# A change to a kernel

A Trainium2 kernel in raw Bass. Each change is traced through the code before it is run; then its result is given, and at the end why.

## The inputs

From the reference program:

~~~python
D_MODEL = 1024
BATCH = 1
SEQ = 512
DEPTH = 1
MIX_WIDTH = D_MODEL
HEAD_DIM = 64
NSA_HEADS = 8
NSA_KV_GROUPS = 2
HEADS_PER_GROUP = NSA_HEADS // NSA_KV_GROUPS
NSA_WIDTH = NSA_HEADS * HEAD_DIM
KV_WIDTH = NSA_KV_GROUPS * HEAD_DIM
CONV_WIDTH = MIX_WIDTH - NSA_WIDTH
CONV_GROUPS = CONV_WIDTH // HEAD_DIM
CONV_K = 3
CMP_STRIDE = 16
CMP_BLOCK = 2 * CMP_STRIDE
CMP_HIDDEN = 128
SLC_BLOCK = 64
SLC_TOPK = 8
WINDOW = 256
Q_BLOCK = 64
FORCE_BONUS = 1.0e4
N_BUCKETS = 32
MAX_DISTANCE = 128
MEM_HEADS = 4
MEM_HEAD_DIM = 64
MEM_WIDTH = MEM_HEADS * MEM_HEAD_DIM
MEM_LEN = 256
FFN_HIDDEN = -(-8 * D_MODEL // (3 * 256)) * 256
RMS_EPS = 1e-6
NEG_INF = -1e30
IN_SIZES = (NSA_WIDTH,) + (KV_WIDTH,) * 6 + (3 * NSA_HEADS,) + (CONV_WIDTH,) * 3
IN_WIDTH = sum(IN_SIZES)
IN_SPLITS = tuple(int(s) for s in np.cumsum(IN_SIZES)[:-1])
CHUNK = 64
LEFT_CHUNKS = 8
A_HEADS = 8
A_HEAD_DIM = 64
A_WIDTH = A_HEADS * A_HEAD_DIM
REL_CLIP = 128
B_HEADS = 4
B_HEAD_DIM = 128
def setup_inputs(seed=0):
    out = dict(first_inputs(seed))
    for name, value in second_inputs(seed + 1).items():
        if name != "x":
            out[name + "_2"] = value
    return out
def setup_inputs(seed=0):
    import zlib
    import numpy as np
    out = dict(_drawn_inputs(seed))
    spreads = {}
    factors = {'b_ada_2': 6.157,
     'norm1_g_2': 8.0,
     'conv_w_2': 4.907,
     'conv_b_2': 64.0,
     'b_igate_2': 64.0,
     'b_fgate_2': 5.329,
     'rel_bias_2': 8.0,
     'mlstm_norm_g_2': 22.005,
     'norm2_g_2': 8.0,
     'final_g_2': 7.875}
    for name, (base, spread) in spreads.items():
        noise = np.random.default_rng([zlib.crc32(name.encode()), seed]).standard_normal(out[name].shape)
        drawn = base * np.exp(spread * noise) if base else spread * noise
        out[name] = __import__('jax').numpy.asarray(drawn.astype(out[name].dtype))
    for name, factor in factors.items():
        out[name] = (out[name] * factor).astype(out[name].dtype)
    return out
~~~

## The kernel

This version passes the check below. Parts that the changes do not touch are left out, as marked.

~~~python
from contextlib import ExitStack
import math
import numpy as np
import concourse.bass as bass
from concourse import mybir
F32 = mybir.dt.float32
F32R = mybir.dt.float32r
U32 = mybir.dt.uint32
ALU = mybir.AluOpType
ACT = mybir.ActivationFunctionType
AX = mybir.AxisListType
P = 128
T = 512
NT = T // P
D = 1024
KD = D // P
# ... lines 17 to 47 left out
def small_columns():
    at = 0
    for name, n in [("norm0", 8), ("norm1", 8), ("norm2", 8), ("norm3", 8), ("norm4", 8), ("norm5", 8),
# ... lines 51 to 76 left out
def padded(tiles):
    return np.pad(tiles, ((0, 0), (0, 0), (0, D - tiles.shape[2])))
def token_tiles(w):
    return w.reshape(4, 2, P, 512).transpose(0, 2, 1, 3).reshape(4, P, 1024)
def weight_stream(i):
# ... lines 82 to 86 left out
    for j in range(4):
        for c in (1816, 2328, 1304):
            out.append(tile_k(w_in[:, c + j * P:c + (j + 1) * P]))
            n = 3 * j + (1816, 2328, 1304).index(c) - 2
# ... lines 91 to 101 left out
    ada = i["w_ada_2"][0].reshape(KD, P, 6, D).transpose(2, 0, 1, 3).reshape(6 * KD, P, D)
    for m in range(KF):
        out += [wg[m:m + 1], wu[m:m + 1], ada[ADA_AT[m]:ADA_AT[m + 1]]]
    wd = tile_k(i["ffn_wd"][0])
    out.append(np.pad(wd, ((0, 0), (0, 0), (0, 256))).reshape(8, P, 3, 1024).transpose(0, 2, 1, 3).reshape(24, P, 1024))
    w2 = i["w_in_2"][0]
    out.append(tile_k(w2[:, 1536:2560]))
    gates = np.zeros((D, P), np.float32)
# ... lines 110 to 122 left out
    v = i["peer_v_2"][0].reshape(P, P, D).transpose(1, 0, 2)
    rows = i["peer_u_2"][0].reshape(P, P, D).transpose(1, 0, 2)
# ... lines 125 to 134 left out
def spread(table, index, keep):
    out = np.full((table.shape[0],) + index.shape, -BIG, np.float32)
    out[:, keep] = table[:, index[keep]]
# ... lines 138 to 149 left out
def smalls(i):
    a = {"norm%d" % n: cols(i["norms"][0, n]) for n in range(6)}
# ... lines 152 to 161 left out
def build(nc, weights, x_in, mem_in, smalls_in, consts_in, sel_in, win_in, cmp_in, band_in, out):
    ctx = ExitStack()
    with ctx:
        def sb(name, shape, dt=F32):
            return ctx.enter_context(nc.sbuf_tensor(name, shape, dt))
        def sem(name):
            return ctx.enter_context(nc.semaphore(name))
        gates_dram = nc.dram_tensor("gates_spread", (NB, P, TD, JB), F32, kind="Internal").ap()
        acts_dram = nc.dram_tensor("expert_acts", (NE, P, TD), F32, kind="Internal").ap()
        ring = sb("ring", [P, RING, D])
        xT = sb("xT", [P, KD, T])
        w_split = sb("weight_split", [P, 2, 2, D], F32R)
# ... lines 174 to 178 left out
        rms = sb("rms", [P, T])
        full = sb("full", [P, T])
        rstd = sb("rstd", [P, T])
# ... lines 182 to 236 left out
        yF = at(1024, 8, T)
        ff_split = split("hidden_layer_split", arena_base, 5120, 2, KF, T)
        qk2 = at(3500, 8, T)
        cv2 = at(7596, 8, T)
# ... lines 241 to 256 left out
        mrow = (rms, full)
# ... lines 258 to 269 left out
        keys = at(26176, 2, D)
# ... lines 271 to 285 left out
        gathered_rows = at(21056, GR, D)
# ... lines 287 to 294 left out
        peer_tok = at(0, NT, D)
        late_split = split("late_weight_split", h_base, 0, WS, 2, D)
        bank = [ctx.enter_context(nc.psum_tensor(f"bank{n}", [P, T], F32)) for n in range(6)]
        wide = ctx.enter_context(nc.psum_tensor("bank6_and_7", [P, 2 * T], F32))
# ... lines 299 to 304 left out
        def sm(name, k=0, n=1, rows=P):
            a = SMALL[name][0] + k
            return small[0:rows, a:a + n]
# ... lines 308 to 323 left out
        low_ready = sem("low_ready")
        bias_negated = sem("bias_negated")
        sq_ready = sem("square_ready")
        sq_summed = sem("square_summed")
        rms_ready = sem("rms_ready")
        normed = sem("normed")
        proj_done = sem("proj_done")
        evac_act = sem("evacuated_by_act")
        evac_dve = sem("evacuated_by_dve")
        act_chain = sem("act_chain")
        dve_chain = sem("dve_chain")
        logits_ready = sem("logits_ready")
        qk_done = sem("qk_done")
        prob_ready = sem("prob_ready")
        prob_turned = sem("prob_turned")
        probT_ready = sem("probT_ready")
        pv_done = sem("pv_done")
        head_out = sem("head_group_out")
        cmp_logits = sem("cmp_logits")
        cmp_shifted = sem("cmp_shifted")
        cmp_prob = sem("cmp_prob")
        cmp_valued = sem("cmp_valued")
        cmp_zeroed = sem("cmp_zeroed")
# ... lines 347 to 352 stand in the diff
        gates_sig = sem("gates_sigmoid")
        conv_ready = sem("conv_ready")
        cmp_hidden = sem("cmp_hidden")
        cmp_pe_ready = sem("cmp_pe_ready")
        cmp_gelu = sem("cmp_gelu")
        cmp_turned = sem("cmp_turned")
        cmp_turned_out = sem("cmp_turned_out")
        cmp_kv = sem("cmp_kv")
        cmp_done = sem("cmp_done")
        turned = sem("turned")
        mrow_out = sem("mrow_out")
        eps_set = sem("eps_set")
        x3_ready = sem("x3_ready")
        cond_ready = sem("cond_ready")
        ada_done = sem("ada_done")
        conv2_acc = sem("conv2_acc")
        conv2_ready = sem("conv2_ready")
        ones_ready = sem("ones_ready")
        rows_ln = sem("rows_ln")
        rows_m = sem("rows_m")
        rows_exp = sem("rows_exp")
        cols_done = sem("cols_done")
        cols_out = sem("cols_out")
# ... lines 376 to 421 left out
        PROJ = [("qk", "V" * 8, "0123"), ("conv", "V" * 12, "01"), ("vtok", "A" * 4, "2345"), ("w_out", "A" * 8, "01"),
                ("mk", "A" * 2, "01"), ("mv", "A" * 2, "23"), ("mq", "V" * 2, "01"), ("mo", "A" * 8, "01"),
                ("ffn", "VF" * KF, "01"), ("wd", "A" * 8, "01"),
                ("cv2", "A" * 8, "01"), ("if", "A", "01"), ("vb", "A" * 4, "2345"), ("va", "A" * 4, "2345"),
                ("og", "A" * 4, "67"), ("qk2", "A" * 8, "67"), ("branch", "AAVV" * KD, "0123"),
                ("w_out2", "V" * 8, "01"), ("pq", "A" * 16, "01")]
        last_tile = {"vtok": lambda n: 3, "mv": lambda n: 1, "mo": lambda n: n // 4, "wd": lambda n: 3 * n + 2,
                     "va": lambda n: 3, "vb": lambda n: 3, "branch": lambda n: n // 4 * 3 + (0, 1, 2, 2)[n % 4]}
        first, takers, bank_of, tile_of, tiles_ = {}, "", [], [], 0
        for name, who, banks in PROJ:
            first[name] = len(takers)
            takers += who
            bank_of += [int(banks[n % len(banks)]) for n in range(len(who))]
            tile_of += [tiles_ + last_tile.get(name, lambda n: n)(n) for n in range(len(who))]
            tiles_ = tile_of[-1] + 1
        assert tiles_ == KINDS.count("S")
        last_job = {tile: j for j, tile in enumerate(tile_of)}
        def taken(j):
            who = takers[j]
            if who == "F":
                return full_ready, full_base["ff"] + takers[:j + 1].count(who)
            return (evac_act if who == "A" else evac_dve), takers[:j + 1].count(who)
        NORMS = [8, 4, 8, 8, 8, 8, 8, 8, 8, 8, 8]
        norm_base = [sum(NORMS[:n]) for n in range(len(NORMS) + 1)]
        SPLITS = [(0, 8), (1, 4), (2, 8), (4, 8), ("om", 2), (6, 8), ("ff", KF), (8, 8), ("yb", 4),
                  ("ya", 4), ("y2", 8), (9, 8)]
        split_base, at_ = {}, 0
        for name, n in SPLITS:
            split_base[name] = at_
            at_ += n
        split_count = dict(SPLITS)
# ... lines 453 to 458 stand in the diff
            plain_norms.append(plain_norms[-1] + (0 if idx in split_base else NORMS[idx]))
        def splits_before(idx):
            later = [split_base[n] for n in split_base if not isinstance(n, str) and n >= idx]
            return min(later) if later else at_
        def square_sum_in(idx):
            return square_acc if idx == 3 else rms[:, :]
        def whole(n):
            return (rms if n % 2 == 0 else full)[:, :]
        U_WIN, U_SEL, U_MEM, U_BAND = 0, 32, 64, 80
        G_WIN, G_CMP, G_SEL, G_MEM, G_BAND, GROUPS = 0, 4, 8, 12, 16, 20
        S_BANK = (0, 1, 6, 7)
        def nsa_unit(i):
            return i // NH, (i % NH) // 2 + 4 * (i % 2)
        def win_blocks(i):
            return min(i // NH + 1, 3)
        def causal_blocks(i):
            return i // NH + 1
        def wait(eng, semaphore, value):
            if not isinstance(value, int) or value > 0:
                eng.wait_ge(semaphore, value)
        block = ctx.enter_context(nc.Block())
        n_tiles = weights.shape[0]
        BEFORE = n_tiles - 3 * NE - 2
        assert BEFORE == len(KINDS)
        def freed(n):
            kind = KINDS[n]
            return {"S": w_ready, "R": raw_used, "A": ada_used}[kind], KINDS[:n + 1].count(kind)
# ... lines 486 to 512 left out
        def _(sp):
            def load(n, slot):
                sp.dma_start(ring[:, slot, :], weights[n]).then_inc(tile_loaded[slot], 16)
            def load_x(k):
                sp.dma_start(xT[:, k, :], x_in[k]).then_inc(x_loaded[k], 16)
# ... lines 518 to 567 left out
            for k in range(KD):
                sp.wait_ge(normed, plain_norms[10] + k + 1)
# ... lines 570 to 572 left out
        def _(pool):
            flat_biases = [b.rearrange("p a b -> p (a b)")[:, n:n + D] for b in (bias_win, bias_sel)
                           for n in range(0, NH * b.shape[2], D)]
# ... lines 576 to 580 left out
            def add_square(idx, k):
                n = norm_base[idx] + k
                pool.wait_ge(sq_ready, n + 1)
                sum_ = square_sum_in(idx)
                if k > 1:
                    pool.wait_ge(sq_summed, n - 1)
                elif idx != 3:
                    pool.wait_ge(rms_ready, idx)
                    pool.wait_ge(low_ready, splits_before(idx))
                    pool.wait_ge(normed, plain_norms[idx])
                before = sq[:, (n - 1) % 2, :] if k == 1 else sum_
                nc.gpsimd.tensor_tensor(sum_, before, sq[:, n % 2, :], ALU.add).then_inc(sq_summed, 1)
            count = 0
            for n, kind in enumerate(KINDS):
                if kind != "S":
                    continue
                if count == 13:
                    pool.wait_ge(bias_loaded, 48)
                if 13 <= count < 13 + NEGATED:
                    negate(count - 13)
                count += 1
                pool.wait_ge(w_high, count)
                nc.gpsimd.tensor_tensor(w_split[:, (count - 1) % 2, 1, :], ring[:, n % RING, :],
                                        w_split[:, (count - 1) % 2, 0, :], ALU.subtract).then_inc(w_ready, 1)
                for idx, name in POOLED.items():
# ... lines 606 to 611 stand in the diff
                nc.gpsimd.tensor_tensor(w[:, 1, :], ring[:, (BEFORE + e) % RING, :], w[:, 0, :],
                                        ALU.subtract).then_inc(w_lo_ready, 1)
            expert_rows = weights.rearrange("n p d -> (n p) d")
            def gather(j):
                if j == 0:
                    pool.wait_ge(rows_ready, 1)
                wait(pool, gather_used, j - GR + 1)
                pick = row_at[:, j // PICKS, j % PICKS:j % PICKS + 1]
                nc.gpsimd.indirect_dma_start(gathered_rows[:, j % GR, :], None, expert_rows,
                                             bass.IndirectOffsetOnAxis(ap=pick, axis=0)).then_inc(gathered[j % GR], 16)
            issued = 0
            for e in range(2 * NE):
                if e < NE or e % 2 == 0:
                    split_low(e)
                while issued < 2 * PICKS and gather_after(issued) <= e:
                    gather(issued)
                    issued += 1
            assert issued == 2 * PICKS
        @block.scalar
        def _(act_e):
            a = nc.scalar
            def link(ins, n=[0]):
                n[0] += 1
                ins.then_inc(act_chain, 1)
                act_e.wait_ge(act_chain, n[0])
            act_e.dma_start(small[:, :], smalls_in).then_inc(consts_in_sem, 16)
            for k in range(0, KD, 2):
                act_e.dma_start(xT[:, k, :], x_in[k]).then_inc(x_loaded[k], 16)
                if k == 0:
                    act_e.dma_start(const[:, :], consts_in).then_inc(consts_in_sem, 16)
            def square(idx, k, src, free=T):
                n = norm_base[idx] + k
                if n >= 2:
                    act_e.wait_ge(sq_summed, n - 1)
                a.activation(sq[:, n % 2, 0:free], src(k), ACT.Square).then_inc(sq_ready, 1)
            def root(idx, width, free=T):
                act_e.wait_ge(sq_summed, norm_base[idx + 1])
                wait(act_e, normed, plain_norms[idx])
                wait(act_e, low_ready, splits_before(idx))
                a.activation(rms[:, 0:free], bank[7][:, 0:free], ACT.Sqrt, bias=eps[:, 0:1],
                             scale=1.0 / width).then_inc(rms_ready, 1)
            def norm(idx, src, width, free=T, ready=None):
                for k in range(NORMS[idx]):
                    if ready:
                        act_e.wait_ge(*ready(k))
                    square(idx, k, src, free)
                root(idx, width, free)
            def root_table():
                a.activation(tiny[:, :], eps[:, 0:1], ACT.Sqrt)
            def take_and_norm(idx, name, dst, between=None):
                for k in range(KD):
                    take(first[name] + k, dst[:, k, :])
                    if k == 0 and name == "wd":
                        act_e.wait_ge(ada_done, 6)
                    act_e.wait_ge(*taken(first[name] + k))
                    square(idx, k, lambda k: dst[:, k, :])
                    if between:
                        between(k)
                root(idx, D)
            def high(name, k, dst, free=T, shift=None):
# ... lines 672 to 676 left out
                a.activation(dst, whole(n)[:, 0:free], ACT.Copy).then_inc(high_ready, 1)
            def raw_high(idx, k, gain):
                a.activation(h_split[:, 0, k, :], xT[:, k, :], ACT.Copy, scale=gain(k)).then_inc(high_ready, 1)
# ... lines 680 to 682 left out
            split_tiles = [n for n, kind in enumerate(KINDS) if kind == "S"]
            w_count = [0]
            def weight_high(j, ahead=1):
                upto = tile_of[j] + 1
# ... lines 687 to 689 left out
            def cast_upto(upto):
                while w_count[0] < min(upto, len(split_tiles)):
# ... lines 692 to 699 left out
                    a.activation(w_split[:, s % 2, 0, :], ring[:, n % RING, :], ACT.Copy).then_inc(w_high, 1)
            def take(j, dst, func=ACT.Copy, scale=1.0, m=P, n=T, bias=0.0):
                weight_high(j)
                act_e.wait_ge(proj_done, j + 1)
                return a.activation(dst, bank[bank_of[j]][0:m, 0:n], func, scale=scale, bias=bias).then_inc(evac_act, 1)
            def exponential(u0, i, blocks, col):
                u, w = u0 + i, P * blocks(i)
                act_e.wait_ge(logits_ready, u + 1)
                a.activation(prob[:, u % 4, 0:w], prob[:, u % 4, 0:w], ACT.Exp, scale=-1.0,
                             bias=least[:, col(i):col(i) + 1],
                             accum_out=total[:, col(i):col(i) + 1]).then_inc(prob_ready, 1)
            def softmax(u0, units, blocks, col, after=None, begun=0):
                for pair in range(units // 2 + 1):
                    for half in range(2):
# ... lines 714 to 717 left out
                        if i >= 0:
# ... lines 719 to 722 left out
                            a.activation(probT[:, u % 2, 0:w], bank[2 + u % 2][:, 0:w],
                                         ACT.Copy).then_inc(probT_ready, 1)
# ... lines 725 to 728 left out
            for k in range(KD):
                act_e.wait_ge(x_loaded[k], 16)
                raw_high(0, k, lambda k: sm("norm0", k))
                square(0, k, lambda k: xT[:, k, :])
                if k in (1, 4):
                    weight_high(first["qk"] + k // 4, ahead=0)
            root(0, D)
# ... lines 736 to 753 left out
            a.activation(hid[:, 0, :, 0:NCMP], turned_hid[:, 0:2], ACT.Copy)
            a.activation(hid_four[:, :, :, 0:NCMP], turned_hid[:, 2:4].unsqueeze(2).to_broadcast([P, 2, 4, NCMP]),
                         ACT.Copy).then_inc(cmp_turned_out, 1)
            weight_high(j + 7)
            act_e.wait_ge(cmp_kv, 1)
            for g in range(2):
                rows_ = slice(g * HD, (g + 1) * HD)
                a.activation(kcmp_diag[rows_, g, 0:NCMP], bank[2][rows_, 0:NCMP], ACT.Copy).then_inc(cmp_done, 1)
            for n in range(4):
                rows_ = slice(32 * n, 32 * n + 32)
                a.activation(vcmp_diag[rows_, :, n, :], bank[2][rows_, 128:256].rearrange("p (g d) -> p g d", g=2),
                             ACT.Copy).then_inc(cmp_done, 1)
# ... lines 766 to 781 left out
            for t in range(NT):
                take(j + t, vtok[:, t, :], n=408, scale=rcol[:, t:t + 1])
# ... lines 784 to 787 left out
            for t in range(NT):
                act_e.wait_ge(cmp_shifted, t + 1)
                a.activation(prob[:, t, 0:256], prob[:, t, 0:256], ACT.Exp, scale=-1.0).then_inc(cmp_prob, 1)
            for t in range(NT):
# ... lines 792 to 795 left out
                a.activation(probT[:, t % 2, 0:256], bank[2 + t % 2][:, 0:256],
                             ACT.Copy).then_inc(cmp_turned_out, 1)
# ... lines 798 to 813 left out
            a.activation(o_mean[:, 1, :], o_mean[:, 0, :], ACT.Sqrt, bias=eps[:, 0:1],
                         scale=1.0 / 512).then_inc(o_rms, 1)
            act_e.dma_start(memT, mem_in.rearrange("k p m -> p k m")).then_inc(mem_loaded, 16)
            for c in range(4):
                act_e.wait_ge(o_turned, c + 1)
                a.activation(merged[:, 0, c, :], bank[(6, 7, 2, 3)[c]][:, :], ACT.Copy,
                             scale=sm("gn_nsa", c)).then_inc(o_high, 1)
            act_e.wait_ge(mem_loaded, 16)
            norm(2, lambda k: memT[:, k, :], D, NM)
# ... lines 823 to 829 left out
            take_and_norm(3, "w_out", yT, between=memory_highs)
            before_ = lambda k: act_e.wait_ge(normed, plain_norms[3] + k + 1)
# ... lines 832 to 834 left out
            def split_and_square(k):
                before_(k)
                raw_high(4, k, lambda k: sm("norm2", k))
                square(4, k, lambda k: xT[:, k, :])
# ... lines 839 to 843 left out
            for k in range(2, KD):
                split_and_square(k)
            root(4, D)
            weight_high(first["mo"])
            softmax(U_MEM, 16, lambda i: 2, lambda i: i)
            highs("om", om_split)
            root_table()
            take_and_norm(5, "mo", yT)
            weight_high(first["ffn"])
            for k in range(KD):
                act_e.wait_ge(normed, plain_norms[5] + k + 1)
                raw_high(6, k, lambda k: sm("norm4", k))
                square(6, k, lambda k: xT[:, k, :])
            root(6, D)
            a.activation(condT[:, :], sm("cond", 0, 8), ACT.Silu).then_inc(cond_ready, 1)
            for m in range(KF):
                j = first["ffn"] + 2 * m
                weight_high(j)
                act_e.wait_ge(*taken(j))
                a.activation(ff_gate[:, m % 2, :], ff_gate[:, m % 2, :], ACT.Silu).then_inc(ff_silu, 1)
                weight_high(j + 1)
                if m:
# ... lines 866 to 874 stand in the diff
                act_e.wait_ge(conv2_acc, k + 1)
                a.activation(cv2[:, k, :], conv_acc[:, k % 2, :], ACT.Silu,
                             bias=sm("conv_b2", k)).then_inc(conv2_ready, 1)
            for k in range(8):
                take(first["cv2"] + k, cv2[:, k, :])
                if k >= 2:
                    conv2_silu(k - 2)
            take(first["if"], row_i, ACT.Identity, m=BH, bias=sm("b_if", 0, 1, BH))
            cast_upto(tile_of[first["vb"]])
            conv2_silu(6)
            conv2_silu(7)
            act_e.wait_ge(ones_ready, 1)
            for t in range(NT):
                j = first["vb"] + t
                weight_high(j)
                act_e.wait_ge(proj_done, j + 1)
                a.activation(vb[:, t, :, 0:P], bank[bank_of[j]][:, :].rearrange("p (h d) -> p h d", h=BH),
                             ACT.Copy).then_inc(evac_act, 1)
            cast_upto(tile_of[first["vb"]] + 3)
            act_e.wait_ge(f_row, 1)
            link(a.activation(row_a, row_f, ACT.Abs))
            link(a.activation(row_a, row_a, ACT.Exp, scale=-1.0))
            a.activation(row_a, row_a, ACT.Ln, bias=eps[0:BH, 1:2]).then_inc(rows_ln, 1)
            for t in range(NT):
                take(first["va"] + t, va[:, t, :])
                if t == 0:
                    act_e.wait_ge(rows_m, 1)
                    a.activation(row_f, row_f, ACT.Exp, scale=-1.0).then_inc(rows_exp, 1)
            def take_mrow(h):
# ... lines 904 to 907 left out
                a.activation(mrow[h % 2][:, :], bank[4 + h % 2][:, :], ACT.Copy).then_inc(mrow_out, 1)
            def decay(i):
# ... lines 910 to 915 left out
                last = a.activation(wdec[:, i % 2, 0:P], wdiag[:, i % 2, :], ACT.Exp, scale=-1.0, bias=b_s)
                if w > P:
                    last = a.activation(wdec[:, i % 2, P:w], mrow[h % 2][:, (s + 1) * P:T], ACT.Exp,
                                        scale=-1.0, bias=b_s)
                last.then_inc(decay_ready, 1)
            for n in range(12):
                if n < 4:
                    take(first["og"] + n, sig_o[:, n, :])
                elif n < 11:
                    take(first["qk2"] + n - 4, qk2[:, n - 4, :], scale=QS if n < 8 else 1.0)
                if n == 0:
                    act_e.wait_ge(cols_done, 1)
                    a.activation(tcol[:, 0:32], bank[2][:, 0:32], ACT.Copy).then_inc(cols_out, 1)
# ... lines 929 to 938 left out
                if n == 9:
                    act_e.wait_ge(hb_sq, 1)
                    a.activation(den[:, 16:32], den[:, 0:16], ACT.Sqrt, bias=eps[:, 0:1],
                                 scale=1.0 / P).then_inc(hb_rms, 1)
# ... lines 943 to 966 left out
            for k in range(KD):
                weight_high(first["w_out2"] + k)
                act_e.wait_ge(*taken(first["w_out2"] + k))
                square(9, k, lambda k: xT[:, k, :])
            root(9, D)
            weight_high(first["pq"])
            highs(9, h_split, shift=lambda k: mod[:, 24 + k:25 + k])
            def take_scores(m):
                act_e.wait_ge(score_done, m + 1)
                a.activation(s_all[:, :, m, :], bank[2 + m % 4].rearrange("p (a b) -> p a b", a=NT),
                             ACT.Copy).then_inc(score_out, 1)
# ... lines 978 to 982 left out
            def split_high(e):
# ... lines 984 to 989 left out
                a.activation(split_of(e)[:, 0, :], ring[:, n % RING, :], ACT.Copy).then_inc(w_hi_ready, 1)
# ... lines 991 to 994 left out
            def stage_gates(n):
# ... lines 996 to 999 left out
                a.activation(
                    stage[:, half].rearrange("p b (t j) -> p b t j", t=GT)[:, :, 4 * q:4 * q + 4, :].rearrange(
                        "p b t j -> p t b j"),
                    bank[2 + n % 3][:, :].rearrange("p (t b j) -> p t b j", t=4, j=JB), ACT.Copy).then_inc(staged, 1)
# ... lines 1004 to 1008 left out
            act_e.wait_ge(w_used, KINDS.count("S"))
            split_high(0)
            split_high(1)
            def weighted_high(e):
# ... lines 1013 to 1015 left out
                a.activation(p_split[:, e % PS, 0, :], weighed[:, e % 2, :], ACT.Copy).then_inc(p_hi_ready, 1)
# ... lines 1017 to 1037 left out
            a.activation(peer_tok[:, 0, :], wide[:, :], ACT.Copy).then_inc(acc_copied, 1)
            for c in range(2):
# ... lines 1040 to 1043 left out
                for t in range(ND):
                    a.activation(peer_tok[:, 1 + t, c * T:(c + 1) * T], bank[OUT_BANK[c][t]][:, :],
                                 ACT.Copy).then_inc(peer_copied, 1)
            norm(10, lambda k: xT[:, k, :], D, ready=lambda k: (x3_ready, k + 1))
        @block.vector
        def _(dve):
            v = nc.vector
            chain = [0]
            def link(ins):
                chain[0] += 1
                ins.then_inc(dve_chain, 1)
                dve.wait_ge(dve_chain, chain[0])
# ... lines 1056 to 1064 left out
            def low(name, k, dst, free=T, shift=None):
                n = split_base[name] + k
                dve.wait_ge(high_ready, n + 1)
                if shift is not None:
                    v.scalar_tensor_tensor(out=dst(1), in0=whole(n)[:, 0:free], scalar=shift(k), in1=dst(0),
                                           op0=ALU.add, op1=ALU.subtract).then_inc(low_ready, 1)
# ... lines 1071 to 1078 left out
            def norm(idx, src, dst, gain, free=T, shift=None, add=False):
                dve.wait_ge(rms_ready, idx + 1)
                link(v.reciprocal(rstd[:, 0:free], rms[:, 0:free]))
                if idx in split_base:
                    def one(k, out_):
                        return v.scalar_tensor_tensor(out=out_, in0=src(k), scalar=gain(k), in1=rstd[:, 0:free],
                                                      op0=ALU.mult, op1=ALU.mult)
                    split_all(idx, one, dst, free, shift)
                    return
                for k in range(NORMS[idx]):
                    one = v.scalar_tensor_tensor(out=src(k) if add else dst(k), in0=src(k), scalar=gain(k),
                                                 in1=rstd[:, 0:free], op0=ALU.mult, op1=ALU.mult)
                    if add:
                        link(one)
                        v.tensor_tensor(dst(k), dst(k), src(k), ALU.add).then_inc(normed, 1)
                    else:
                        one.then_inc(normed, 1)
            def raw_low(idx, k, gain):
                dve.wait_ge(high_ready, split_base[idx] + k + 1)
                v.scalar_tensor_tensor(out=h_split[:, 1, k, :], in0=xT[:, k, :], scalar=gain(k), in1=h_split[:, 0, k, :],
                                       op0=ALU.mult, op1=ALU.subtract).then_inc(low_ready, 1)
            def late_rstd(idx):
                dve.wait_ge(rms_ready, idx + 1)
                link(v.reciprocal(rstd[:, :], rms[:, :]))
            def scaled(j, dst, scale=1.0):
                dve.wait_ge(proj_done, j + 1)
                v.scalar_tensor_tensor(out=dst, in0=bank[bank_of[j]][:, :], scalar=scale, in1=rstd[:, :],
                                       op0=ALU.mult, op1=ALU.mult).then_inc(evac_dve, 1)
            def add_and_split(idx, gain, late, late_gain):
                dve.wait_ge(rms_ready, idx + 1)
                link(v.reciprocal(rstd[:, :], rms[:, :]))
                for k in range(KD + 1):
                    if k < KD:
                        link(v.scalar_tensor_tensor(out=yT[:, k, :], in0=yT[:, k, :], scalar=gain(k), in1=rstd[:, :],
                                                    op0=ALU.mult, op1=ALU.mult))
                        v.tensor_tensor(xT[:, k, :], xT[:, k, :], yT[:, k, :], ALU.add).then_inc(normed, 1)
# ... lines 1115 to 1117 left out
            def leave(group, heads, col, where, gate=None, adds=None, scaled=False):
                o = bank[4 + group % 2][:, 0:heads * HD].rearrange("p (h d) -> p h d", h=heads)
                by = rrec[:, col:col + heads]
                if not scaled:
                    link(v.reciprocal(by, total[:, col:col + heads]))
# ... lines 1123 to 1135 left out
                v.tensor_tensor(where, where, part, ALU.add).then_inc(head_out, 1)
            def attend(u0, units, per, blocks, bias, col, done, after=None):
                for pair in range(units // 2 + 3):
                    for i in (2 * pair, 2 * pair + 1):
# ... lines 1140 to 1146 left out
                        if bias is None:
                            v.tensor_scalar(x, s, 0.0, 3.0e38, ALU.add, ALU.min,
                                            accum_out=least[:, col(i):col(i) + 1]).then_inc(logits_ready, 1)
                        else:
                            v.tensor_tensor_reduce(x, s, bias(i), 1.0, 3.0e38, ALU.add, ALU.min,
# ... lines 1152 to 1162 left out
            for k in range(KD):
                raw_low(0, k, lambda k: sm("norm0", k))
# ... lines 1165 to 1168 left out
            for kv in range(2):
                for half in range(2):
                    one = v.tensor_tensor(placed[:, 2 * kv + half, :].rearrange("p (n j) -> p n j", j=16),
                                          qk[:, 4 + kv, :].rearrange("p (n j) -> p n j", j=16),
                                          sm("pe", 16 * half, 16).unsqueeze(1).to_broadcast([P, 32, 16]), ALU.add)
# ... lines 1174 to 1176 left out
            for j in range(4):
# ... lines 1178 to 1183 left out
                link(v.tensor_scalar(y, cx, sm("conv_w", j), None, ALU.mult))
                for k in range(1, 3):
                    link(v.scalar_tensor_tensor(out=y[:, k:T], in0=cx[:, 0:T - k], scalar=sm("conv_w", 4 * k + j),
                                                in1=y[:, k:T], op0=ALU.mult, op1=ALU.add))
# ... lines 1188 to 1202 left out
            def conv_rstd(pair):
                if pair == 0:
                    dve.wait_ge(rms_ready, 2)
                    link(v.reciprocal(rstd[:, :], rms[:, :]))
            attend(U_WIN, 32, NH, win_blocks, win_bias, lambda i: i // NH * NH + nsa_unit(i)[1], window_out,
                   after=conv_rstd)
            for t in range(NT):
# ... lines 1210 to 1212 left out
                link(v.tensor_tensor(x, bank[S_BANK[t]][:, 0:256].rearrange("p (h n) -> p h n", h=NH),
                                     bias_cmp[:, :, t, :], ALU.add))
# ... lines 1215 to 1217 left out
            for t in range(NT):
                dve.wait_ge(cmp_prob, t + 1)
                link(v.tensor_reduce(total[:, 64 + NH * t:64 + NH * t + NH],
                                     prob[:, t, 0:256].rearrange("p (h n) -> p h n", h=NH), AX.X, ALU.add))
            link(v.reciprocal(rrec[:, 64:96], total[:, 64:96]))
# ... lines 1223 to 1229 left out
            def conv_value(k, out_):
                return v.scalar_tensor_tensor(out=out_, in0=conv[:, 3 * k, :], scalar=sm("gn_conv", k), in1=rstd[:, :],
# ... lines 1232 to 1241 left out
            link(v.reciprocal(o_mean[:, 0, :], o_mean[:, 1, :]))
# ... lines 1243 to 1245 left out
            for c in range(4):
                dve.wait_ge(o_high, c + 1)
                v.scalar_tensor_tensor(out=merged[:, 1, c, :], in0=bank[(6, 7, 2, 3)[c]][:, :],
                                       scalar=sm("gn_nsa", c), in1=merged[:, 0, c, :],
                                       op0=ALU.mult, op1=ALU.subtract).then_inc(o_low, 1)
            norm(2, lambda k: memT[:, k, :], lambda part, k: m_split[:, part, k, :], lambda k: sm("mem_norm", k), NM)
            add_and_split(3, lambda k: sm("norm1", k), 4, lambda k: sm("norm2", k))
# ... lines 1253 to 1262 left out
            add_and_split(5, lambda k: sm("norm3", k), 6, lambda k: sm("norm4", k))
            sums = sq[:, :, :].rearrange("p a b -> p (a b)")
            ada_at = [n for n, kind in enumerate(KINDS) if kind == "A"]
            def ada_tile(c):
# ... lines 1267 to 1269 left out
                if c == 0:
                    dve.wait_ge(cond_ready, 1)
                    dve.wait_ge(sq_summed, norm_base[7])
# ... lines 1273 to 1275 left out
                else:
                    dve.wait_ge(ada_used, c)
                    ins = v.scalar_tensor_tensor(out=sums, in0=w, scalar=condT[:, c % KD:c % KD + 1], in1=sums,
                                                 op0=ALU.mult, op1=ALU.add)
                ins.then_inc(ada_used, 1)
            def hidden_value(m, out_):
                j = first["ffn"] + 2 * m + 1
                dve.wait_ge(proj_done, j + 1)
                link(v.tensor_tensor(out_, bank[bank_of[j]][:, :], rstd[:, :], ALU.mult))
                dve.wait_ge(ff_silu, m + 1)
                return v.tensor_tensor(out_, out_, ff_gate[:, m % 2, :], ALU.mult)
            for m in range(KF):
                if m >= 2:
                    dve.wait_ge(full_ready, full_base["ff"] + m - 1)
                scaled(first["ffn"] + 2 * m, ff_gate[:, m % 2, :])
                for c in range(ADA_AT[m], ADA_AT[m + 1]):
                    ada_tile(c)
                value("ff", m, hidden_value)
                if m:
                    low("ff", m - 1, lambda part: ff_split[:, part, m - 1, :])
            low("ff", KF - 1, lambda part: ff_split[:, part, KF - 1, :])
            dve.wait_ge(ada_done, 6)
            link(v.tensor_tensor(mod[:, :], bank[6][:, 0:48], sm("b_ada", 0, 48), ALU.add))
            link(v.scalar_tensor_tensor(out=gmod[:, 0:8], in0=mod[:, 8:16], scalar=1.0, in1=sm("norm1_2", 0, 8),
# ... lines 1300 to 1306 stand in the diff
            dve.wait_ge(band_loaded, 16)
            flat_band = bias_band.rearrange("p a b -> p (a b)")
            link(v.tensor_scalar(flat_band, flat_band, -1.0, None, ALU.mult))
            for k in range(8):
                sem_, val = taken(first["cv2"] + k)
                dve.wait_ge(sem_, val)
                if k >= 2:
                    dve.wait_ge(conv2_ready, k - 1)
                y, u = conv_acc[:, k % 2, :], cv2[:, k, :]
                link(v.tensor_scalar(y, u, sm("conv_w2", 24 + k), None, ALU.mult))
                for d in range(1, 4):
                    one = v.scalar_tensor_tensor(out=y[:, d:T], in0=u[:, 0:T - d],
                                                 scalar=sm("conv_w2", 8 * (3 - d) + k), in1=y[:, d:T],
                                                 op0=ALU.mult, op1=ALU.add)
                    if d < 3:
                        link(one)
                    else:
                        one.then_inc(conv2_acc, 1)
            dve.wait_ge(proj_done, first["if"] + 1)
            link(v.tensor_copy(row_f, bank[bank_of[first["if"]]][32:32 + BH, :]))
            v.tensor_scalar(row_f, row_f, sm("b_if", 1, 1, BH), None, ALU.add).then_inc(f_row, 1)
            dve.wait_ge(rows_ln, 1)
            link(v.scalar_tensor_tensor(out=row_b, in0=row_f, scalar=0.0, in1=row_a, op0=ALU.min, op1=ALU.subtract))
            link(v.memset(row_f, 0.0))
            link(v.tensor_tensor_scan(row_a, row_b, row_f, 0.0, ALU.add, ALU.add))
            link(v.tensor_tensor(row_b, row_i, row_a, ALU.subtract))
            link(v.tensor_tensor_scan(row_i, row_b, row_b, 0.0, ALU.max, ALU.max))
            v.tensor_tensor(row_f, row_a, row_i, ALU.add).then_inc(rows_m, 1)
            dve.wait_ge(cols_out, 1)
            scale = P ** -0.5
            for i in range(BH * NT + 1):
                if i < BH * NT:
# ... lines 1339 to 1343 left out
                    v.tensor_tensor(wdiag[:, i % 2, :], mrow[h % 2][:, s * P:(s + 1) * P],
                                    const[:, C_TRI:C_TRI + P], ALU.add).then_inc(diag_ready, 1)
                if i >= 1:
# ... lines 1347 to 1353 left out
                    v.scalar_tensor_tensor(out=wqk[:, h % 2, WQK_AT[s]:WQK_AT[s] + w], in0=bank[n % 2][:, 0:w], scalar=scale,
                                           in1=wdec[:, n % 2, 0:w], op0=ALU.mult, op1=ALU.mult).then_inc(lqk_ready, 1)
                if i >= 1 and (i - 1) % NT == NT - 1:
                    h = (i - 1) // NT
                    dve.wait_ge(lpv_done, h + 1)
                    for t in range(NT):
# ... lines 1360 to 1364 left out
                        link(v.reciprocal(d, d))
# ... lines 1366 to 1369 left out
            v.tensor_reduce(den[:, 0:16], hsq.rearrange("p t (h d) -> p (t h) d", h=BH), AX.X, ALU.add).then_inc(hb_sq, 1)
            dve.wait_ge(hb_rms, 1)
            link(v.reciprocal(den[:, 0:16], den[:, 16:32]))
# ... lines 1373 to 1376 left out
            def yb_value(c, out_):
                dve.wait_ge(turned, 2 + c + 1)
                return v.scalar_tensor_tensor(out=out_, in0=bank[2 + c][:, :], scalar=sm("mlstm_g", c),
# ... lines 1380 to 1387 left out
            for m in range(KD):
# ... lines 1389 to 1395 left out
                value("y2", m, lambda k, out_: v.tensor_tensor(out_, gate_ab[:, 2, :], gate_ab[:, 3, :], ALU.add))
# ... lines 1397 to 1399 left out
            for k in range(8):
                j = first["w_out2"] + k
                dve.wait_ge(proj_done, j + 1)
                v.scalar_tensor_tensor(out=xT[:, k, :], in0=bank[bank_of[j]][:, :], scalar=mod[:, 16 + k:17 + k],
                                       in1=xT[:, k, :], op0=ALU.mult, op1=ALU.add).then_inc(evac_dve, 1)
            dve.wait_ge(evac_dve, taken(first["w_out2"] + 7)[1])
            norm(9, lambda k: xT[:, k, :], lambda part, k: h_split[:, part, k, :], lambda k: gmod[:, 8 + k:9 + k],
# ... lines 1407 to 1411 left out
            def dot(j):
# ... lines 1413 to 1416 left out
                v.tensor_tensor_reduce(rows_, rows_, wide[:, :], 1.0, 0.0, ALU.mult, ALU.add,
# ... lines 1418 to 1423 left out
            def between(t):
# ... lines 1425 to 1440 left out
            for t in range(NT):
                tops = s_top[:, t].rearrange("p (h b) k -> p h b k", b=2)
                for lo, hi, c0, width in ((0, 4, 0, 16), (4, 16, 64, 4)):
                    shape = [P, PH, hi - lo, width]
                    one = v.tensor_tensor(cand[:, :, c0:c0 + (hi - lo) * width].rearrange("p h (a b) -> p h a b", b=width),
                                          tops[:, :, 0, lo:hi].unsqueeze(3).to_broadcast(shape),
                                          tops[:, :, 1, 0:width].unsqueeze(2).to_broadcast(shape), ALU.add)
                link(one)
                between(t)
                each(PH, lambda h: v.max(best[:, h, 0:8], cand[:, h]))
                between(t)
                place = c_top.rearrange("p (h k) -> p h k", h=PH)
                each(PH, lambda h: v.max_index(place[:, h, 0:8], best[:, h, 0:8], cand[:, h]))
                between(t)
                each(PH, lambda h: v.match_replace(cand_left[:, h], best[:, h, 0:8], cand[:, h], -3.0e38))
                between(t)
                each(PH, lambda h: v.max(best[:, h, 8:16], cand_left[:, h]))
                between(t)
                each(PH, lambda h: v.max_index(place[:, h, 8:16], best[:, h, 8:16], cand_left[:, h]))
                between(t)
# ... lines 1461 to 1468 left out
                between(t)
                v.scalar_tensor_tensor(out=rank[:, 0], in0=c_vals[:, 1], scalar=-12.0, in1=c_vals[:, 0],
                                       op0=ALU.add, op1=ALU.max)
# ... lines 1472 to 1474 left out
                link(v.tensor_tensor(rank[:, 1], rank[:, 1], c_vals[:, 3], ALU.add))
                between(t)
                found = bank[5][:, P:3 * P].rearrange("p (h b k) -> p h b k", h=PH, b=2)
                for half in range(2):
                    link(v.tensor_tensor(eqs.rearrange("p h k a -> p (h k) a"),
                                         rank[:, half].unsqueeze(2).to_broadcast(by_pick), steps, ALU.is_equal))
                    between(t)
                    link(v.tensor_tensor(eqs, eqs, found[:, :, half, :].unsqueeze(2).to_broadcast([P, PH, TOPK, TOPK]),
                                         ALU.mult))
                    between(t)
                    one = v.tensor_reduce(chosen[:, t, half * P:(half + 1) * P],
                                          eqs.rearrange("p h k a -> p (h k) a"), AX.X, ALU.add)
# ... lines 1487 to 1490 left out
                    between(t)
                if t == 0:
                    for n, base in enumerate((BEFORE + 2 * NE, BEFORE + NE)):
                        link(v.tensor_scalar(row_of[:, n, :], chosen[:, 0, P:2 * P], float(P), float(base * P),
                                             ALU.mult, ALU.add))
                        link(v.tensor_tensor(row_of[:, n, :], row_of[:, n, :], chosen[:, 0, 0:P], ALU.add))
# ... lines 1497 to 1499 left out
            for t in range(NT):
                one = v.tensor_reduce(gsum[:, 0, t, :], by_head(expd[:, t]), AX.X, ALU.add)
            link(one)
            link(v.reciprocal(gsum[:, 1], gsum[:, 0]))
# ... lines 1504 to 1530 left out
            def axpy(j):
# ... lines 1532 to 1538 left out
                v.scalar_tensor_tensor(out=wide[:, :], in0=rows_, scalar=coef[:, j:j + 1], in1=wide[:, :],
                                       op0=ALU.mult, op1=ALU.add).then_inc(gather_used, 1)
# ... lines 1541 to 1575 left out
            for k in range(KD):
                dve.wait_ge(peer_turned, k + 1)
                v.scalar_tensor_tensor(out=xT[:, k, :], in0=bank[2 + k % 2][:, :], scalar=mod[:, 40 + k:41 + k],
                                       in1=xT[:, k, :], op0=ALU.mult, op1=ALU.add).then_inc(x3_ready, 1)
            dve.wait_ge(x3_ready, KD)
            norm(10, lambda k: xT[:, k, :], lambda k: hT[:, k, :], lambda k: sm("final_g", k))
        @block.tensor
        def _(pe):
# ... lines 1584 to 1600 left out
            def square_sum(idx, k, free=T):
                n = norm_base[idx] + k
                pe.wait_ge(sq_ready, n + 1)
                if k == 0 and idx:
                    pe.wait_ge(rms_ready, idx)
                mm(bank[7][:, 0:free], ones, sq[:, n % 2, 0:free], start=(k == 0),
                   stop=(k == NORMS[idx] - 1)).then_inc(sq_summed, 1)
            def norm(idx, free=T):
                for k in range(NORMS[idx]):
                    square_sum(idx, k, free)
            def keep_busy(count, b=5):
                for n in range(count):
                    mm(bank[b][:, :], ones, const[:, 0:T], start=True, stop=True)
            def sum_over_partitions(idx):
                last_square = norm_base[idx] + KD - 1
                pe.wait_ge(sq_summed, last_square - 1)
                pe.wait_ge(rms_ready, idx)
                mm(bank[7][:, :], ones, square_sum_in(idx), start=True, stop=False)
                pe.wait_ge(sq_ready, last_square + 1)
# ... lines 1620 to 1631 left out
            def parts_of(pair, *index):
                return [pair[(slice(None), part) + index] for part in range(2)]
# ... lines 1634 to 1641 left out
            def project(chunks, n=T, ready=None):
# ... lines 1643 to 1645 left out
                for k, (w, x) in enumerate(chunks):
                    if ready:
                        ready(k)
# ... lines 1649 to 1655 left out
            def dense(count, x, ready=None, n=T):
                for m in range(count):
                    w = weight()
                    project(tile_chunks(w, x), n=n, ready=ready if m == 0 else None)
                    release(1)
            def token_major(x, n, tiles=NT, per=2, before=None):
                width = D // per
# ... lines 1663 to 1725 left out
            def turn(count, src, free, base):
                for c in range(count):
# ... lines 1728 to 1734 left out
            def split_and_sum(idx):
                def ready(k):
# ... lines 1737 to 1739 left out
                return ready
            dense(1, h_split, ready=split_and_sum(0))
# ... lines 1742 to 1744 left out
            pe.wait_ge(rms_ready, 1)
            for t in range(NT):
                last = mm(bank[7][:, t:t + 1], rstd[:, t * P:(t + 1) * P], ident[:, 0:1], start=True, stop=True)
# ... lines 1748 to 1773 left out
            for g in range(2):
                mm(bank[2][:, 0:NCMP], sm("w2k", g * P, P), hid[:, 0, g, 0:NCMP], start=(g == 0), stop=(g == 1))
            for g in range(2):
                last = mm(bank[2][:, 128 + g * HD:128 + (g + 1) * HD], hid_four[:, g].rearrange("p a b -> p (a b)"),
                          sm("w2v", 0, HD), start=True, stop=True)
# ... lines 1779 to 1808 left out
            pe.wait_ge(rms_ready, 2)
# ... lines 1810 to 1856 left out
            for m in range(8):
# ... lines 1858 to 1861 left out
                project(chunks, ready=first_merged if m == 0 else None)
                release(1)
                if m == 0:
                    norm(2, NM)
            dense(1, m_split, ready=after_split(2), n=NM)
# ... lines 1867 to 1869 left out
            dense(1, h_split, ready=split_and_sum(4))
# ... lines 1871 to 1880 left out
            for half in range(2):
                w = weight()
                for m in range(4):
                    project(tile_chunks(w, om_split, 2, 2 * m), ready=after_split("om") if half == m == 0 else None)
# ... lines 1885 to 1896 left out
            for m in range(KF):
                w = weight()
                project(tile_chunks(w, h_split), ready=split_and_sum(6) if m == 0 else None)
# ... lines 1900 to 1929 left out
            norm(8)
            keep_busy(7)
            dense(8, h_split, ready=after_split(8))
# ... lines 1933 to 1939 left out
            def block(i):
# ... lines 1941 to 1943 left out
                mm(bank[i % 2][:, 0:T - s * P], cv2[:, 4 + h, s * P:(s + 1) * P], cv2[:, h, s * P:T],
# ... lines 1945 to 2011 left out
            dense(8, y2_split, ready=after_split("y2"))
# ... lines 2013 to 2021 left out
            for m in range(16):
                w = weight()
                project(tile_chunks(w, h_split), ready=after_split(9) if m == 0 else None)
# ... lines 2025 to 2088 left out
def kernel(**inputs):
# ... lines 2090 to 2110 left out
    return _np.ascontiguousarray(_np.asarray(got).reshape(D, T).T).reshape(1, T, D)
~~~

## The check

Each version is built for the chip and then run in the instruction-level simulator with its race detector on. The run must end, and the outputs must be finite and agree with the reference within bounds. A version can fail by a data race, a semaphore race, a deadlock, NaN or inf, wrong values, a read of memory that it has not written, or a refusal by the build. The simulator fills memory that was never written with NaN and refuses most reads of bytes that still belong to an earlier tile. The race detector takes semaphore waits and drains, with what follows from them, as order. Queue order serves between TensorE's matmuls and transposes, except in the row-tile case below; on another engine it does not order a compute instruction's write after an earlier compute instruction's read, whatever the distance. It also counts as data races, when nothing orders them, two engines on one PSUM bank and 32-partition quadrant, reads included; two matmuls from different row tiles of one tiling mode into one bank and quadrant; and two Pool instructions in which different Q7 cores both read or both write the same 16 partitions, the cores being counted from each operand's start partition. A wait on an engine's compute instruction covers its earlier compute instructions. Most reads of SBUF or PSUM bytes last written under another tensor's name are refused, padding included.

## Change 1, to the kernel above

~~~diff
--- before.py
+++ after.py
@@ -347,6 +347,11 @@
         o_square = sem("o_square")
         o_rms = sem("o_rms")
         o_normed = sem("o_normed")
+        ff_scaled = sem("ff_output_scaled_by_act")
+        ff_inverse = sem("ff_inverse")
+        ff_inverse_copied = sem("ff_inverse_copied")
+        ff_multiplied = sem("ff_multiplied_by_pool")
+        ff_added = sem("ff_added_by_pool")
         o_turned = sem("o_turned")
         o_high = sem("o_high")
         o_low = sem("o_low")
@@ -453,6 +458,7 @@
         LATE = (0, 4, 6)
         full_base = {name: split_base[name] - sum(split_count[n] for n in LATE if split_base[n] < split_base[name])
                      for name in split_base}
+        BY_POOL = (3, 6)
         POOLED = {3: "w_out", 7: "wd", 9: "w_out2"}
         plain_norms = [0]
         for idx in range(len(NORMS)):
@@ -606,6 +612,13 @@
                     for k in range(1, KD - 1):
                         if tile_of[first[name] + k] + 2 == count:
                             add_square(idx, k)
+                if count == tile_of[first["cv2"]]:
+                    pool.wait_ge(ff_scaled, len(BY_POOL))
+                    pool.wait_ge(ff_inverse, 1)
+                    for i, k in enumerate(BY_POOL):
+                        nc.gpsimd.tensor_tensor(yF[:, k, :], yF[:, k, :], rstd[:, :], ALU.mult).then_inc(ff_multiplied, 1)
+                        pool.wait_ge(ff_multiplied, i + 1)
+                        nc.gpsimd.tensor_tensor(xT[:, k, :], xT[:, k, :], yF[:, k, :], ALU.add).then_inc(ff_added, 1)
             def split_low(e):
                 pool.wait_ge(w_hi_ready, e + 1)
                 w = split_of(e)
@@ -866,9 +879,16 @@
                     high("ff", m - 1, ff_split[:, 0, m - 1, :])
             high("ff", KF - 1, ff_split[:, 0, KF - 1, :])
             root_table()
-            take_and_norm(7, "wd", yF)
+            def scale_for_pool(k):
+                if k in BY_POOL:
+                    act_e.wait_ge(sq_ready, norm_base[7] + k + 1)
+                    a.activation(yF[:, k, :], yF[:, k, :], ACT.Copy, scale=sm("norm5", k)).then_inc(ff_scaled, 1)
+            take_and_norm(7, "wd", yF, between=scale_for_pool)
+            act_e.wait_ge(ff_inverse, 1)
+            a.activation(bank[6][:, :], rstd[:, :], ACT.Copy).then_inc(ff_inverse_copied, 1)
             act_e.dma_start(bias_band, band_in.rearrange("p (a b) -> p a b", a=NH)).then_inc(band_loaded, 16)
-            norm(8, lambda k: xT[:, k, :], D, ready=lambda k: (normed, plain_norms[7] + k + 1))
+            norm(8, lambda k: xT[:, k, :], D, ready=lambda k: (
+                (ff_added, BY_POOL.index(k) + 1) if k in BY_POOL else (normed, plain_norms[7] + k + 1)))
             weight_high(first["cv2"])
             highs(8, h_split, shift=lambda k: mod[:, k:k + 1])
             def conv2_silu(k):
@@ -1300,7 +1320,20 @@
                                         op0=ALU.add, op1=ALU.mult))
             link(v.scalar_tensor_tensor(out=gmod[:, 8:16], in0=mod[:, 32:40], scalar=1.0, in1=sm("norm2_2", 0, 8),
                                         op0=ALU.add, op1=ALU.mult))
-            norm(7, lambda k: yF[:, k, :], lambda k: xT[:, k, :], lambda k: sm("norm5", k), add=True)
+            dve.wait_ge(rms_ready, 8)
+            v.reciprocal(rstd[:, :], rms[:, :]).then_inc(ff_inverse, 1)
+            dve.wait_ge(ff_inverse, 1)
+            mine = [k for k in range(KD) if k not in BY_POOL]
+            for i, k in enumerate(mine):
+                product_ = bank[3 + i % 2][:, :]
+                if i == 1:
+                    dve.wait_ge(ff_inverse_copied, 1)
+                if i >= 2:
+                    dve.wait_ge(normed, plain_norms[7] + mine[i - 2] + 1)
+                link(v.scalar_tensor_tensor(out=product_, in0=yF[:, k, :], scalar=sm("norm5", k), in1=bank[6][:, :] if i else rstd[:, :],
+                                            op0=ALU.mult, op1=ALU.mult))
+                v.tensor_tensor(xT[:, k, :], xT[:, k, :], product_, ALU.add).then_inc(
+                    normed, k - (mine[i - 1] if i else -1))
             norm(8, lambda k: xT[:, k, :], lambda part, k: h_split[:, part, k, :], lambda k: gmod[:, k:k + 1],
                  shift=lambda k: mod[:, k:k + 1])
             v.memset(vb[:, :, :, P:P + 1], 1.0).then_inc(ones_ready, 1)
~~~

### Trace

1. The diff, in order.
- Five semaphores: `ff_scaled`, `ff_inverse`, `ff_inverse_copied`, `ff_multiplied`, `ff_added`.
- `BY_POOL = (3, 6)`.
- Pool: at one S-tile count, it multiplies `yF[3]` and `yF[6]` by `rstd` and adds them into `xT`.
- ACT: scales `yF[3]` and `yF[6]` in place through `between`, copies `rstd` into bank 6, and changes the waits of norm 8.
- DVE: the norm-7 add becomes an explicit loop over six k, with products in banks 3 and 4, and `normed` steps of 1 or 2.

2. `normed` counts. `mine` = [0,1,2,4,5,7]. The increment is `k - (mine[i - 1] if i else -1)`: 1, 1, 1, 2, 1, 2, total 8. After k=4 the value is plain_norms[7]+5, after k=5 it is +6, after k=7 it is +8. Waits of the form `plain_norms[7] + k + 1` therefore keep their meaning for the DVE tiles, and later bases such as plain_norms[8] still hold. Only DVE increments `normed` here, in order.

3. Can ACT's in-place scale race the square? `take` writes `yF[3]`, `act_e.wait_ge(*taken(...))` follows, and `square(7, 3)` increments `sq_ready`. NORMS sums to 52 before index 7, so the scale waits for 52+3+1 = 56, exactly the value that square produces. For k=6 it is 59. The sum of squares uses the unscaled value, already stored in `sq`. PE and Pool read `sq`, not `yF`. `ACT.Copy` with a [P,1] scale is the form `raw_high` uses, and `sm("norm5", k)` is one column. Write after read is closed by the `sq_ready` wait.

4. Where does Pool stop, and can it hold up what it waits for? `wd` has eight jobs with `last_tile` 3n+2. With base B its tiles are B..B+23, and cv2 starts at B+24. The block runs once, when `count == B+24`, after the split of tile B+23 has incremented `w_ready`. The pooled squares for index 7 come at count B+3k+4, the last (k=6) at B+22, so all precede the block. PE can thus finish wd 7, and ACT can take it, square it and reach `root(7)`. Casting tile B+24 ahead reuses the slot of tile B+22, whose low half is already made. The exact waits of `cast_upto` are left out, but nothing Pool still owes is an input of tiles up to B+23.

5. Cycle test over the new waits. ACT ends `take_and_norm` with rms_ready = 8, needing only `low_ready` for ff and sums already made. DVE waits rms_ready 8, computes the reciprocal, and gives `ff_inverse` = 1. ACT then copies and gives `ff_inverse_copied`. Pool has ff_scaled = 2 and proceeds. DVE i=0 uses `rstd`; i=1 waits for the copy. ACT norm 8 waits `normed` for k=0,1,2, `ff_added` ≥ 1 for k=3, `normed` for 4 and 5, `ff_added` ≥ 2 for 6, `normed` +8 for 7. No wait depends on a later one.

6. Pool data. First trip: `yF[3]` is scaled (ff_scaled ≥ 2 covers both) and `rstd` is complete (ff_inverse). The multiply is in place, then `ff_multiplied` ≥ 1, then the add into `xT[3]`. Second trip: `yF[6]`, wait 2, `xT[6]`. The GPSIMD page of the Trainium skill says consecutive Pool instructions do not hold the Q7 cores back from each other; here every operand starts at partition 0, so each core touches its own 16 partitions, and the dependent pair has a wait anyway. All operands are SBUF, hence legal for Pool.

7. Earlier users of `xT[3]` and `xT[6]`: ACT raw_high/square(6), and DVE raw_low and the norm-5 add. `ff_inverse` covers DVE's earlier instructions and `ff_scaled` covers ACT's. DVE's loop skips k=3 and 6, so neither `xT` nor `yF` is touched by both engines.

8. Bank 6. It held the ada sums in columns 0:48. DVE waits `ada_done` 6, reads them in a linked add into `mod`, and only then issues the reciprocal that gives `ff_inverse`. ACT writes after that. DVE reads bank 6 only from i=1, after `ff_inverse_copied`. Does ACT touch it meanwhile? Its following work is a DMA, squares from `xT`, and `root(8)` on bank 7. PE's `norm(8)` is on bank 7. The next job in bank 6 is `og`, far behind `after_split(8)`. All 512 columns are written before the read.

9. Banks 3 and 4. i=0 → 3, i=1 → 4, i=2 → 3 and so on. The product is linked before its add reads it. i=2 waits `normed` ≥ base+1, the add of i=0; i=3 waits +2; i=5 (k=7) waits mine[3]+1 = 5. Write after read is closed. wd and cv2 use banks 0 and 1, and `keep_busy` defaults to 5. PE lines 1900 to 1929 are left out, so any non-default bank there cannot be confirmed. Earlier memory attention users of 3 and 4 are finished through the chain to rms_ready 8. The next PE users (`vb`, banks 2345) follow the cv2 projections, which need the norm-8 splits.

10. Are the DVE operands legal? The PSUM page of the Trainium skill allows one PSUM tensor input and 4-byte writes. The product has `yF` in SBUF and bank 6 as its one PSUM input, with an fp32 output. The add has `xT` in SBUF and one bank. For i=0 both inputs are SBUF, starting at partition 0.

11. Reuse of `rstd`, `rms` and `yF`. Norm 8 overwrites `rstd` after rms_ready 9. ACT issued root(8) behind its copy, and behind squares that waited ff_added 2, so ACT's and Pool's reads are both done. `root(8)` rewrites `rms` after `normed` base+8, past the reciprocal's read. `vb` memset and later arena writes come behind the same chain. The band DMA was already issued while `yF` was being read, and now starts later. SP lines 518 to 567 are left out; nothing printed shows a load placed over `yF` at this point.

12. Values. Pool tiles get (y·g)·rstd, the others (y·g)·rstd too, from i=1 on from a copied fp32 inverse. The result is the same function to rounding.

13. No fault follows from the printed lines. The riskiest access is DVE and ACT sharing bank 6 after the ada sums, closed by `ff_inverse` in one direction and `dve.wait_ge(ff_inverse_copied, 1)` in the other. Next is Pool's read of `rstd` against norm 8's rewrite, closed by `ff_added` feeding the squares. The forecast is a pass, with residual doubt in the omitted PE and SP lines.

Verdict before the run: it passes the check (chance of passing: 87 in 100).

### Result

The version passed the check. It also gave the right result on a Trainium2 chip.

## Why change 1 passed

A near version failed with a data race:

~~~text
PsumBankConflict: PSUM bank conflict (core 0): Activation READ(bank6_and_7) and the earlier DVE READ(bank6_and_7) both use PSUM bank 6, partitions 0-31, and nothing orders them: the earlier instruction is DVE instruction #500 and engine Activation is only synchronized with DVE instructions through #499.
[cut]
~~~

From that version to this one:

~~~diff
--- before.py
+++ after.py
@@ -349,5 +349,5 @@
         o_normed = sem("o_normed")
         ff_scaled = sem("ff_output_scaled_by_act")
-        ff_inverse = sem("ff_inverse_in_psum")
+        ff_inverse = sem("ff_inverse")
         ff_inverse_copied = sem("ff_inverse_copied")
         ff_multiplied = sem("ff_multiplied_by_pool")
@@ -615,5 +615,5 @@
                 if count == tile_of[first["cv2"]]:
                     pool.wait_ge(ff_scaled, len(BY_POOL))
-                    pool.wait_ge(ff_inverse_copied, 1)
+                    pool.wait_ge(ff_inverse, 1)
                     for i, k in enumerate(BY_POOL):
                         nc.gpsimd.tensor_tensor(yF[:, k, :], yF[:, k, :], rstd[:, :], ALU.mult).then_inc(ff_multiplied, 1)
@@ -886,5 +886,5 @@
             take_and_norm(7, "wd", yF, between=scale_for_pool)
             act_e.wait_ge(ff_inverse, 1)
-            a.activation(rstd[:, :], bank[6][:, :], ACT.Copy).then_inc(ff_inverse_copied, 1)
+            a.activation(bank[6][:, :], rstd[:, :], ACT.Copy).then_inc(ff_inverse_copied, 1)
             act_e.dma_start(bias_band, band_in.rearrange("p (a b) -> p a b", a=NH)).then_inc(band_loaded, 16)
             norm(8, lambda k: xT[:, k, :], D, ready=lambda k: (
@@ -1322,12 +1322,14 @@
                                         op0=ALU.add, op1=ALU.mult))
             dve.wait_ge(rms_ready, 8)
-            v.reciprocal(bank[6][:, :], rms[:, :]).then_inc(ff_inverse, 1)
+            v.reciprocal(rstd[:, :], rms[:, :]).then_inc(ff_inverse, 1)
             dve.wait_ge(ff_inverse, 1)
             mine = [k for k in range(KD) if k not in BY_POOL]
             for i, k in enumerate(mine):
                 product_ = bank[3 + i % 2][:, :]
+                if i == 1:
+                    dve.wait_ge(ff_inverse_copied, 1)
                 if i >= 2:
                     dve.wait_ge(normed, plain_norms[7] + mine[i - 2] + 1)
-                link(v.scalar_tensor_tensor(out=product_, in0=yF[:, k, :], scalar=sm("norm5", k), in1=bank[6][:, :],
+                link(v.scalar_tensor_tensor(out=product_, in0=yF[:, k, :], scalar=sm("norm5", k), in1=bank[6][:, :] if i else rstd[:, :],
                                             op0=ALU.mult, op1=ALU.mult))
                 v.tensor_tensor(xT[:, k, :], xT[:, k, :], product_, ALU.add).then_inc(
~~~

Bank 6 is the most fragile place: DVE and ACT both use it in the same stretch. DVE first reads the ada sums there for `mod`, in a linked add. Only later does `v.reciprocal(rstd[:, :], rms[:, :])` raise `ff_inverse`, which releases ACT's copy into the bank. DVE returns to bank 6 only at i = 1, behind `dve.wait_ge(ff_inverse_copied, 1)`. The i = 0 product takes `rstd` instead, through `bank[6][:, :] if i else rstd[:, :]`.

The near version wrote the reciprocal into bank 6. One `ff_inverse` then released both ACT's copy out of the bank and DVE's first product, which read the same bank. The message reports Activation READ against DVE READ on bank 6, with ACT synchronized only through #499. Likely #499 is the reciprocal and #500 the first `scalar_tensor_tensor`. The message does not print the instructions.

The deciding rule is in the message and in the Trainium skill's PSUM page: two engines on one bank and quadrant collide, reads against reads included. That page reports an error and mostly wrong data for colliding reads on trn2. The near version on a chip: not run.

The trace in hindsight. The forecast was right. Step 8 decided it by ordering bank 6 in both directions, and step 13 named it as the riskiest access.

Step 5 is false: "needing only `low_ready` for ff and sums already made". `root(7)` also waits `normed` at plain_norms[7], which is 16 (norms 3 and 5, eight each), and ACT waits `ada_done` 6 before it. Neither depends on the new semaphores, so the absence of a cycle stands.

Recounted and correct: `normed` steps 1, 1, 1, 2, 1, 2; squares 56 and 59; last pooled square at B+22.

Steps 4, 9 and 11 left doubts about the omitted `cast_upto`, PE and SP lines. The pass shows no reported conflict there.

To carry over. When a value shared by two engines moves into or out of PSUM, check that every pair of accesses to that bank and quadrant is ordered, two reads included; one semaphore that releases both readers orders neither against the other.
